# A change to a kernel

A Trainium2 kernel in raw Bass. Each change is traced through the code before it is run; then its result is given, and at the end why.

## The inputs

From the reference program:

~~~python
D_MODEL = 1024
BATCH = 1
SEQ = 256
DEPTH = 2
N_A_LAYERS = DEPTH // 2
N_B_LAYERS = DEPTH - N_A_LAYERS
N_DENSE_LAYERS = (DEPTH + 1) // 2
N_MOE_LAYERS = DEPTH // 2
SB_HEADS = 16
SB_HEAD_DIM = D_MODEL // SB_HEADS
MLA_HEADS = 16
Q_LORA_RANK = 384
KV_LORA_RANK = 256
QK_NOPE_DIM = 64
QK_ROPE_DIM = 32
V_HEAD_DIM = 64
ROPE_THETA = 10000.0
D_FF_DENSE = 2816
N_EXPERTS = 8
TOP_K = 2
D_FF_EXPERT = 3584
Q_BLOCK = 128
EXPERT_BLOCK = 128
EPS = 1e-6
kernel_name = "yoco_stickbreak_mla_moe_trunk"
_drawn_inputs = setup_inputs
def setup_inputs(seed: int = 0) -> dict:
    key = jax.random.key(seed)
    ks = iter(jax.random.split(key, 32))
    def w(shape, fan_in):
        return jax.random.normal(next(ks), shape, jnp.float32) * (fan_in ** -0.5)
    def g(shape):
        return 1.0 + 0.02 * jax.random.normal(next(ks), shape, jnp.float32)
    sb_w = SB_HEADS * SB_HEAD_DIM
    return {
        "x": jax.random.normal(next(ks), (BATCH, SEQ, D_MODEL), jnp.float32),
        "g_mix": g((DEPTH, D_MODEL)),
        "g_ffn": g((DEPTH, D_MODEL)),
        "sb_w_qkv": w((N_A_LAYERS, D_MODEL, 3 * sb_w), D_MODEL),
        "sb_w_o": w((N_A_LAYERS, sb_w, D_MODEL), sb_w),
        "kv_g_src": g((D_MODEL,)),
        "kv_w_a": w((D_MODEL, KV_LORA_RANK + QK_ROPE_DIM), D_MODEL),
        "kv_g_a": g((KV_LORA_RANK,)),
        "kv_w_b": w((KV_LORA_RANK, MLA_HEADS * (QK_NOPE_DIM + V_HEAD_DIM)), KV_LORA_RANK),
        "kv_g_k_nope": g((QK_NOPE_DIM,)),
        "kv_g_k_pe": g((QK_ROPE_DIM,)),
        "mla_w_q_a": w((N_B_LAYERS, D_MODEL, Q_LORA_RANK), D_MODEL),
        "mla_g_q_a": g((N_B_LAYERS, Q_LORA_RANK)),
        "mla_w_q_b": w((N_B_LAYERS, Q_LORA_RANK, MLA_HEADS * (QK_NOPE_DIM + QK_ROPE_DIM)), Q_LORA_RANK),
        "mla_g_q_nope": g((N_B_LAYERS, QK_NOPE_DIM)),
        "mla_g_q_pe": g((N_B_LAYERS, QK_ROPE_DIM)),
        "mla_w_o": w((N_B_LAYERS, MLA_HEADS * V_HEAD_DIM, D_MODEL), MLA_HEADS * V_HEAD_DIM),
        "ffn_w_gate": w((N_DENSE_LAYERS, D_MODEL, D_FF_DENSE), D_MODEL),
        "ffn_w_up": w((N_DENSE_LAYERS, D_MODEL, D_FF_DENSE), D_MODEL),
        "ffn_w_down": w((N_DENSE_LAYERS, D_FF_DENSE, D_MODEL), D_FF_DENSE),
        "moe_w_router": w((N_MOE_LAYERS, D_MODEL, N_EXPERTS), D_MODEL),
        "moe_b_router": 0.01 * jax.random.normal(next(ks), (N_MOE_LAYERS, N_EXPERTS), jnp.float32),
        "moe_w_gate": w((N_MOE_LAYERS, N_EXPERTS, D_MODEL, D_FF_EXPERT), D_MODEL),
        "moe_w_up": w((N_MOE_LAYERS, N_EXPERTS, D_MODEL, D_FF_EXPERT), D_MODEL),
        "moe_w_down": w((N_MOE_LAYERS, N_EXPERTS, D_FF_EXPERT, D_MODEL), D_FF_EXPERT),
    }
def setup_inputs(seed=0):
    import zlib
    import numpy as np
    out = dict(_drawn_inputs(seed))
    spreads = {}
    factors = {'kv_g_src': 8.0,
     'kv_g_a': 6.13,
     'kv_g_k_nope': 8.0,
     'kv_g_k_pe': 8.0,
     'mla_g_q_a': 6.618,
     'mla_g_q_nope': 8.0,
     'mla_g_q_pe': 8.0,
     'moe_b_router': 101.207}
    for name, (base, spread) in spreads.items():
        noise = np.random.default_rng([zlib.crc32(name.encode()), seed]).standard_normal(out[name].shape)
        drawn = base * np.exp(spread * noise) if base else spread * noise
        out[name] = __import__('jax').numpy.asarray(drawn.astype(out[name].dtype))
    for name, factor in factors.items():
        out[name] = (out[name] * factor).astype(out[name].dtype)
    return out
~~~

## The kernel

This version passes the check below. Parts that the changes do not touch are left out, as marked.

~~~python
from contextlib import ExitStack
import concourse.bass as bass
from concourse import mybir
ALL = slice(None)
F32 = mybir.dt.float32
F32R = mybir.dt.float32r
I32 = mybir.dt.int32
U32 = mybir.dt.uint32
ALU = mybir.AluOpType
ACT = mybir.ActivationFunctionType
AXX = mybir.AxisListType.X
P = 128
D = 1024
S = 256
T = S // P
KD = D // P
HEADS = 16
HD = 64
ROPE = 32
QK = HD + ROPE
RQ = 384
RKV = 256
FD = 2816
FT = FD // P
FE = 3584
NE = 8
CH = 512
NC = FE // CH
EPS = 1e-6
# ... lines 30 to 35 stand in the diff
G_MIX0, G_FFN0, G_KV, G_MIX1, G_FFN1, G_KVA, G_QA, G_KN, G_QN = 0, 8, 16, 24, 32, 40, 42, 45, 46
NG = 47
# ... lines 38 to 75 left out
def build(nc, x_d, gains_d, gpe_d, rope_d, gffn1_d, wr_d, br_d, w, eg, eu, ed, out_d):
    pre = plan(w)
    NPRE = len(pre)
    first = {}
# ... lines 80 to 82 left out
    NI = len(item_units)
    assert NI % RAW == 0 and NI % HI == 0 and NI % LO == 0
    with ExitStack() as ctx:
# ... lines 86 to 98 left out
        def sem(name):
            return ctx.enter_context(nc.semaphore(name))
# ... lines 101 to 104 left out
        xs = put("xs", [P, T, D])
        xTh = put("xTh", [P, KD, S], F32R)
        xTl = put("xTl", [P, KD, S], F32R)
        ident = put("ident", [P, P])
        ones = put("ones", [P, P])
        before = put("before", [P, P])
# ... lines 111 to 120 left out
        eps = put("eps", [P, 1])
        one = put("one", [P, 1])
        ss = put("ss", [P, 4])
        rt = put("rt", [P, 4])
# ... lines 125 to 144 left out
        kva, qa = put("kva", [P, T, RKV + ROPE], off=o), put("qa", [P, T, RQ], off=o + 2304)
# ... lines 146 to 153 left out
        (gbc, iota, onehot, ST, xgh, xgl, sl, hb, hTh, hTl, ysb, lg, mv, mi, ix, is1, is2, msk, gte, pex, ged,
         posm, cnt, rank, sel, slot, gt, ef, junk, tab) = lay(
            ("gbc", [P, D], F32), ("iota", [P, P], F32), ("onehot", [P, T, P], F32), ("ST", [P, S], F32),
            ("xgh", [P, KD, P], F32R), ("xgl", [P, KD, P], F32R), ("sl", [P, 2, CH], F32), ("hb", [P, 2, CH], F32),
            ("hTh", [P, 2, CH], F32R), ("hTl", [P, 2, CH], F32R), ("ysb", [P, D], F32),
# ... lines 159 to 172 stand in the diff
        spm_ready, expo_ready, att_exp, att_ready = sem("spm_ready"), sem("expo_ready"), sem("att_exp"), sem("att_ready")
        oT_raw, oTh_ready, oT_ready = sem("oT_raw"), sem("oTh_ready"), sem("oT_ready")
        x_added = sem("x_added")
        silu_ready, h_ready, fTh_ready, fT_ready = (sem("silu_ready"), sem("h_ready"),
                                                              sem("fTh_ready"), sem("fT_ready"))
        low_out, low_scaled, lowT_raw, lowTh_ready, lowT_ready = (
            sem("low_out"), sem("low_scaled"), sem("lowT_raw"), sem("lowTh_ready"), sem("lowT_ready"))
        kvb_out, qb_out = sem("kvb_out"), sem("qb_out")
        kq_normed, kqT_raw, qT_out, kT_out = sem("kq_normed"), sem("kqT_raw"), sem("qT_out"), sem("kT_out")
        sc_ready, max_ready, p_exp, p_ready = sem("sc_ready"), sem("max_ready"), sem("p_exp"), sem("p_ready")
        pT_raw, pT_ready, mask_ready = sem("pT_raw"), sem("pT_ready"), sem("mask_ready")
# ... lines 184 to 195 stand in the diff
                n *= s
            return n
# ... lines 198 to 203 left out
        class Units:
            def __init__(self, one_unit):
                self.n, self.one_unit = 0, one_unit
            def until(self, n):
                while self.n < min(n, NPRE):
                    self.one_unit(self.n, self.n, unit_floats(self.n))
                    self.n += 1
# ... lines 211 to 216 stand in the diff
                dst = shape_unit(raw[u % RAW], size(dims), *dims)
                if isinstance(src, list):
                    for m, part in enumerate(src):
                        sp.dma_start(dst[:, :, m, :], part).then_inc(raw_landed[u % RAW], 16)
                else:
                    sp.dma_start(dst, src).then_inc(raw_landed[u % RAW], 16)
            def load_item(j, e):
                for i, (kind, c, q) in enumerate(item_units):
                    s = (NPRE + i) % RAW
                    sp.wait_ge(lo_ready, j * NI + (NPRE + i - RAW + 1))
# ... lines 227 to 238 left out
            sp.wait_ge(route_ready, 1)
            over = sp.value_load(tab[0:1, 1:2], min_val=0, max_val=OVER)
            with sp.If(over > 0):
# ... lines 242 to 248 stand in the diff
        def landed(eng, u, j=None):
            s = u % RAW
            tails = sum(pre[v][0] == "tail" for v in range(s, min(u + 1, NPRE), RAW))
            uses = 16 * (u // RAW + 1 + tails)
# ... lines 253 to 259 stand in the diff
            def round_unit(u, n, floats, j=None):
                landed(act, n, j)
                if j is None and u >= HI:
                    act.wait_ge(units_used, u - HI + 1)
                elif j is not None:
                    act.wait_ge(units_used, j * NI + (n - HI + 1))
                act.activation(hi[n % HI][:, 0:floats], raw[n % RAW][:, 0:floats], ACT.Copy).then_inc(hi_ready, 1)
            units = Units(round_unit)
# ... lines 268 to 273 stand in the diff
                    if n:
                        act.wait_ge(units_used, norm_after[n])
                    for k in (2 * b, 2 * b + 1):
                        got = act.activation(xTh[:, k, :], ps[:, 4 + b, (k % 2) * S:(k % 2 + 1) * S], ACT.Copy,
                                             scale=gains[:, g + k:g + k + 1])
# ... lines 279 to 286 stand in the diff
                act.wait_ge(units_used, first["qkv"] + 2 * c + 2)
                b = 4 * (c % 2)
                if c < 4:
                    dst = (qT if c < 2 else kT)[:, 4 * (c % 2):4 * (c % 2) + 4, :]
                    act.activation(dst, ps[:, b:b + 4, 0:S], ACT.Copy, scale=HD ** -0.5 if c < 2 else 1.0).then_inc(qkv_out, 1)
                else:
                    act.activation(v1[:, :, (c - 4) * CH:(c - 3) * CH], ps[:, b:b + T, :], ACT.Copy).then_inc(qkv_out, 1)
            def log_part(h):
# ... lines 295 to 297 left out
                act.activation(ln_[:, h % 4, :], ab[:, h % 4, :], ACT.Exp, scale=-1.0).then_inc(act_done, 1)
                act.wait_ge(act_done, 2 * h + 2)
                act.activation(ln_[:, h % 4, :], ln_[:, h % 4, :], ACT.Ln, bias=one[:]).then_inc(lnp_ready, 1)
# ... lines 301 to 303 left out
            def head_out(layer, p):
                act.wait_ge(oT_raw, 8 * layer + p + 1)
                act.activation(xTh[:, p, :], ps[:, 4 + p % 2, 0:S], ACT.Copy).then_inc(oTh_ready, 1)
            for i in range(HEADS + 4):
                if i < HEADS:
                    log_part(i)
                if 2 <= i < HEADS + 2:
                    att_part(i - 2)
# ... lines 312 to 318 stand in the diff
                nt = 4 if c < 5 else 2
                last = first["gate"] + 4 * c + (3 if c < 5 else 1)
                units.until(last + 4)
                act.wait_ge(units_used, last + 1)
                if c:
                    act.wait_ge(h_ready, c)
                b = 4 * (c % 2)
# ... lines 326 to 338 stand in the diff
                                     scale=gains[:, G_KVA + k:G_KVA + k + 1])
            got.then_inc(lowTh_ready, 1)
            for q in range(2):
                units.until(first["kvb"] + q + 4)
                act.wait_ge(units_used, first["kvb"] + q + 1)
                for n in range(2):
                    for t in range(T):
# ... lines 346 to 349 left out
                        act.activation(kf[:, t, hs, 0:HD], src[:, :, 0:HD], ACT.Copy).then_inc(kvb_out, 1)
            norm_transposed(3, G_MIX1)
# ... lines 352 to 358 stand in the diff
                                     scale=gains[:, G_QA + k:G_QA + k + 1])
            got.then_inc(lowTh_ready, 1)
            for q in range(3):
                units.until(first["qb"] + q + 4)
                act.wait_ge(units_used, first["qb"] + q + 1)
# ... lines 364 to 372 stand in the diff
                act.activation(qT2[0:QK, 2 * g:2 * g + 2, :], ps[0:QK, (2 * g) % 8, :].rearrange("p (h s) -> p h s", h=2),
                               ACT.Copy, scale=gains[0:QK, G_QN:G_QN + 1]).then_inc(qT_out, 1)
            scale = float(QK) ** -0.5
            def p_part(h):
                act.wait_ge(max_ready, h + 1)
                act.activation(pm[:, h % 4, 0:P], pm[:, h % 4, 0:P], ACT.Exp, scale=scale, bias=nm[:, h, 0:1],
                               accum_out=sm[:, h, 0:1]).then_inc(p_exp, 1)
                act.activation(pm[:, h % 4, P:384], pm[:, h % 4, P:384], ACT.Exp, scale=scale, bias=nm[:, h, 1:2],
                               accum_out=sm[:, h, 1:2]).then_inc(p_exp, 1)
            def pt_part(h):
                act.wait_ge(pT_raw, h + 1)
                act.activation(pt[:, h % 4, :], ps[:, 6 + h % 2, 0:384], ACT.Copy).then_inc(pT_ready, 1)
            for i in range(HEADS + 4):
                if i < HEADS:
                    p_part(i)
                if 2 <= i < HEADS + 2:
                    pt_part(i - 2)
# ... lines 390 to 427 stand in the diff
            def after(ins):
                steps[0] += 1
                ins.then_inc(dve_done, 1)
                dve.wait_ge(dve_done, steps[0])
            def subtract_unit(u, n, floats, j=None):
                dve.wait_ge(hi_ready, n + 1 if j is None else j * NI + (n + 1))
                dve.tensor_tensor(lo[n % LO][:, 0:floats], raw[n % RAW][:, 0:floats],
                                  hi[n % HI][:, 0:floats].bitcast(F32), ALU.subtract).then_inc(lo_ready, 1)
            units = Units(subtract_unit)
            def reciprocal_root(k, cols):
# ... lines 438 to 447 stand in the diff
            def norm_transposed(n, g):
                for b in range(4):
                    dve.wait_ge(xTh_ready, 4 * n + b + 1)
                    for k in (2 * b, 2 * b + 1):
                        got = dve.scalar_tensor_tensor(
                            out=xTl[:, k, :], in0=ps[:, 4 + b, (k % 2) * S:(k % 2 + 1) * S], scalar=gains[:, g + k:g + k + 1],
                            in1=xTh[:, k, :].bitcast(F32), op0=ALU.mult, op1=ALU.subtract)
# ... lines 455 to 465 stand in the diff
            dve.tensor_tensor(wrl[:], wr[:], wrh[:].bitcast(F32), ALU.subtract).then_inc(wr_ready, 1)
            normalise(1)
# ... lines 468 to 471 left out
            def softplus_part(h):
                dve.wait_ge(lnp_ready, h + 1)
                dve.scalar_tensor_tensor(out=spb[:, h % 4, :], in0=ps[:, h % 4, 0:384], scalar=0.0, in1=ln_[:, h % 4, :],
                                         op0=ALU.max, op1=ALU.add).then_inc(sp_ready, 1)
            def head_out(layer, p):
                dve.wait_ge(oTh_ready, 8 * layer + p + 1)
                dve.tensor_tensor(xTl[:, p, :], ps[:, 4 + p % 2, 0:S], xTh[:, p, :].bitcast(F32),
                                  ALU.subtract).then_inc(oT_ready, 1)
# ... lines 480 to 489 left out
            for c in range(6):
# ... lines 491 to 496 left out
                b = 4 * (c % 2)
                dve.tensor_tensor(hm[:, 0:nt, :], sg[:, 0:nt, :], ps[:, b:b + nt, S:2 * S], ALU.mult).then_inc(h_ready, 1)
# ... lines 499 to 507 stand in the diff
            for t in range(T):
                after(dve.tensor_tensor_reduce(ra[:].rearrange("p h r -> p (h r)")[:, 0:RKV], kva[:, t, 0:RKV], kva[:, t, 0:RKV],
# ... lines 510 to 512 left out
            dve.engine_nop().then_inc(sumsq_ready, 1)
            reciprocal_root(4, 4)
            for t in range(T):
                dve.tensor_scalar(kva[:, t, 0:RKV], kva[:, t, 0:RKV], rs[:, t:t + 1], None, ALU.mult).then_inc(low_scaled, 1)
                after(dve.scalar_tensor_tensor(out=ra[:, t, :], in0=kva[:, t, RKV:RKV + ROPE], scalar=rs[:, 2 + t:3 + t],
                                               in1=gpe[:, 0, :], op0=ALU.mult, op1=ALU.mult))
            def rotate(dst, src, other, t, heads):
                cos = rope[:, t, 0, :].unsqueeze(1).to_broadcast([P, heads, ROPE])
                sin = rope[:, t, 1, :].unsqueeze(1).to_broadcast([P, heads, ROPE])
                half = ROPE // 2
# ... lines 523 to 550 left out
            dve.engine_nop().then_inc(sumsq_ready, 1)
            reciprocal_root(5, T)
            for t in range(T):
                dve.tensor_scalar(qa[:, t, :], qa[:, t, :], rs[:, t:t + 1], None, ALU.mult).then_inc(low_scaled, 1)
# ... lines 555 to 557 left out
            dve.engine_nop().then_inc(sumsq_ready, 1)
# ... lines 559 to 566 left out
            dve.wait_ge(rms_ready, 6)
# ... lines 568 to 576 left out
            dve.engine_nop().then_inc(sumsq_ready, 1)
            dve.wait_ge(rms_ready, 7)
# ... lines 579 to 586 left out
            for g in range(8):
                dve.wait_ge(kqT_raw, 2 * g + 2)
                dve.tensor_scalar(kT2[0:QK, 2 * g:2 * g + 2, :],
                                  ps[0:QK, (2 * g + 1) % 8, :].rearrange("p (h s) -> p h s", h=2),
                                  gains[0:QK, G_KN:G_KN + 1], None, ALU.mult).then_inc(kT_out, 1)
            dve.wait_ge(mask_ready, 1)
            def max_part(h):
# ... lines 594 to 597 left out
                dve.tensor_scalar(nm[:, h, :], mx[:, h, :], -float(QK) ** -0.5, None, ALU.mult).then_inc(max_ready, 1)
            def share_part(h):
                dve.wait_ge(p_exp, 2 * h + 2)
                after(dve.reciprocal(rc[:, h, :], sm[:, h, :]))
                dve.tensor_scalar(pm[:, h % 4, 0:P], pm[:, h % 4, 0:P], rc[:, h, 0:1], None, ALU.mult).then_inc(p_ready, 1)
                dve.tensor_scalar(pm[:, h % 4, P:384], pm[:, h % 4, P:384], rc[:, h, 1:2], None,
                                  ALU.mult).then_inc(p_ready, 1)
# ... lines 605 to 615 left out
            dve.wait_ge(xT_raw, 20)
# ... lines 617 to 626 left out
            dve.tensor_tensor(ged[:, :, 0], mv[:, :, 1], mv[:, :, 0], ALU.subtract).then_inc(gap_ready, 1)
# ... lines 628 to 631 left out
            dve.tensor_tensor(msk[:], is1[:], is2[:], ALU.add).then_inc(msk_ready, 1)
# ... lines 633 to 647 left out
            for e in range(NE):
                after(dve.tensor_tensor(rank[:, e + 1:e + 2], rank[:, e:e + 1], cnt[:, e:e + 1], ALU.add))
            for r in range(OVER):
# ... lines 651 to 663 stand in the diff
            after(dve.tensor_scalar(ef[:, 0:1], rank[:, NE:NE + 1], float(NE), None, ALU.add))
# ... lines 665 to 706 stand in the diff
                pool.memset(tile[:], value).then_inc(ones_set, 1)
            pool.wait_ge(ones_set, 7)
# ... lines 709 to 713 left out
            pool.affine_select(out=ntri[:], in_=ntri[:], compare_op=ALU.is_ge, fill=0.0, base=0,
                               pattern=[[-1, P]], channel_multiplier=1).then_inc(consts_ready, 1)
# ... lines 716 to 727 left out
            pool.memset(mask[:], 0.0).then_inc(pool_done, 1)
            pool.wait_ge(pool_done, 1)
# ... lines 730 to 736 stand in the diff
        def _(pe):
            def three(out, a, b, start, stop):
                pe.matmul(out, a[0], b[0], start=start, stop=False, skip_group_check=True)
                pe.matmul(out, a[0], b[1], start=False, stop=False, skip_group_check=True)
                return pe.matmul(out, a[1], b[0], start=False, stop=stop, skip_group_check=True)
# ... lines 742 to 754 stand in the diff
            def projection(name, a_h, a_l, tiles, wait_rows):
                for q in range(tiles // 2):
                    wh, wl = split(first[name] + q)
                    for kk in range(2):
                        k = 2 * q + kk
                        wait_rows(k)
                        for t in range(T):
                            for half in range(2):
                                got = three(ps[:, 2 * t + half, :], both(a_h, a_l, ALL, k, slice(t * P, t * P + P)),
                                            both(wh, wl, ALL, kk, slice(half * CH, half * CH + CH)), k == 0, k == tiles - 1)
# ... lines 765 to 777 stand in the diff
                            if c < 4:
                                got = three(ps[:, b + m, 0:S], both(wh, wl, ALL, kk, slice(m * P, m * P + P)),
# ... lines 780 to 783 left out
                    got.then_inc(units_used, 1)
# ... lines 785 to 798 left out
            def v_part(layer, h, values, probs, ready):
                p, r = h // 2, slice(HD * (h % 2), HD * (h % 2) + HD)
                pe.wait_ge(ready, h + 1)
# ... lines 802 to 808 left out
            for i in range(HEADS + 3):
# ... lines 810 to 812 left out
                    sum_part(i - 2)
                if i >= 3:
# ... lines 815 to 821 stand in the diff
                    pe.wait_ge(h_ready, c - 1)
                u0 = first["gate"] + 4 * c
                if c < 5:
# ... lines 825 to 830 stand in the diff
                                    got = three(ps[:, b + m, n * S:(n + 1) * S], both(wh, wl, ALL, kk, slice(m * P, m * P + P)),
                                                both(xTh, xTl, ALL, k, slice(0, S)), k == 0 and n == 0, k == 7)
                            got.then_inc(units_used, 1)
                else:
                    for q in range(2):
                        wh, wl = split(u0 + q)
                        for m in range(2):
                            for kk in range(4):
                                for n in range(2):
                                    k = 4 * q + kk
                                    got = three(ps[:, b + m, n * S:(n + 1) * S], both(wh, wl, ALL, kk, n, slice(m * P, m * P + P)),
                                                both(xTh, xTl, ALL, k, slice(0, S)), k == 0 and n == 0, k == 7)
                        got.then_inc(units_used, 1)
# ... lines 844 to 853 stand in the diff
                            got = three(ps[:, bank + t, 0:cols], both(a_h, a_l, ALL, k, slice(t * P, t * P + P)),
                                        both(wh, wl, ALL, kk, slice(0, cols)), k == 0, k == 7)
                    got.then_inc(units_used, 1)
            def low_transposed(src, tiles, scaled):
                pe.wait_ge(low_scaled, scaled)
                for k in range(tiles):
                    for t in range(T):
# ... lines 861 to 867 stand in the diff
                wh, wl = split(first["kvb"] + q)
                for n in range(2):
                    for t in range(T):
                        for k in range(2):
                            got = three(ps[:, (4 if q == 0 else 0) + 2 * n + t, :], both(cTh, cTl, ALL, k, slice(t * P, t * P + P)),
                                        both(wh, wl, ALL, k, slice(n * CH, n * CH + CH)), k == 0, k == 1)
# ... lines 874 to 882 stand in the diff
                wh, wl = split(first["qb"] + q)
# ... lines 884 to 889 left out
                got.then_inc(units_used, 1)
# ... lines 891 to 922 left out
            projection("mlo", xTh, xTl, KD, lambda k: pe.wait_ge(oT_ready, 8 + k + 1))
            transpose_x(4)
            pe.wait_ge(xT_ready, 20)
# ... lines 926 to 935 left out
            pe.matmul(ps[:, 1, 2 * NE:3 * NE], ones[:], msk[:, 0, :], start=True, stop=False)
# ... lines 937 to 955 stand in the diff
                    done[0] += 1
                    pe.wait_ge(lo_ready, j * NI + (n + 1))
                    return halves(n, kind)
                def hidden(c, n):
                    for q in range(2):
# ... lines 961 to 964 left out
                        got.then_inc(units_used, 1)
                def turn(c):
                    pe.wait_ge(eh_ready, j * NC + (c + 2))
                    pe.wait_ge(ehT_ready, j * NC + (c + 1))
                    for q in range(2):
                        for k in range(2):
                            i = 2 * q + k
# ... lines 972 to 979 stand in the diff
                        for k in range(2):
# ... lines 981 to 985 left out
                        got.then_inc(units_used, 1)
                for c in range(NC):
                    pe.wait_ge(eh_ready, j * NC + max(c, 1))
# ... lines 989 to 1006 stand in the diff
    ang = np.arange(S, dtype=np.float32)[:, None] * freq[None, :]
# ... lines 1008 to 1037 left out
~~~

## The check

Each version is built for the chip and then run in the instruction-level simulator with its race detector on. The run must end, and the outputs must be finite and agree with the reference within bounds. A version can fail by a data race, a semaphore race, a deadlock, NaN or inf, wrong values, a read of memory that it has not written, or a refusal by the build. The simulator fills memory that was never written with NaN and refuses most reads of bytes that still belong to an earlier tile.

## Change 1, to the kernel above

~~~diff
--- before.py
+++ after.py
@@ -30,6 +30,7 @@
 FAR = 4096.0
 OVER = S * 2 // (P + 1)
 ITEMS = NE + OVER
+FILLS = 7
 NEG = -1e30
 UNIT = 2048
 RAW, HI, LO = 7, 3, 3
@@ -159,14 +160,15 @@
             ("lg", [P, T, NE], F32), ("mv", [P, T, 8], F32), ("mi", [P, T, 8], U32), ("ix", [P, T, 8], F32),
             ("is1", [P, T, NE], F32), ("is2", [P, T, NE], F32), ("msk", [P, T, NE], F32), ("gte", [P, T, NE], F32),
             ("pex", [P, T], F32), ("ged", [P, T, 4], F32), ("posm", [P, T, NE], F32), ("cnt", [P, NE], F32),
-            ("rank", [P, NE + 1], F32), ("sel", [P, OVER, NE], F32), ("slot", [P, T, ITEMS], F32),
-            ("gt", [P, T, ITEMS], F32), ("ef", [P, 8], F32), ("junk", [P, NE], F32), ("tab", [P, 8], I32))
+            ("rank", [P, NE + 1], F32), ("sel", [P, OVER, NE], F32), ("slot", [P, T, ITEMS + 1], F32),
+            ("gt", [P, T, ITEMS + 1], F32), ("ef", [P, 8], F32), ("junk", [P, NE], F32), ("tab", [P, 8], I32))
         ps = ctx.enter_context(nc.psum_tensor("ps", [P, 8, CH], F32))
         raw_landed = [sem(f"raw_landed{i}") for i in range(RAW)]
         hi_ready, lo_ready, units_used = sem("hi_ready"), sem("lo_ready"), sem("units_used")
-        consts_in, x_in, ones_set, consts_ready = sem("consts_in"), sem("x_in"), sem("ones_set"), sem("consts_ready")
+        consts_in, ones_set, consts_ready = sem("consts_in"), sem("ones_set"), sem("consts_ready")
+        x_in = [sem(f"x_in{t}") for t in range(T)]
         dve_done, act_done, pool_done = sem("dve_done"), sem("act_done"), sem("pool_done")
-        sumsq_ready, rms_ready, xs_ready = sem("sumsq_ready"), sem("rms_ready"), sem("xs_ready")
+        sumsq_ready, squares_ready, rms_ready, xs_ready = sem("sumsq_ready"), sem("squares_ready"), sem("rms_ready"), sem("xs_ready")
         xT_raw, xTh_ready, xT_ready = sem("xT_raw"), sem("xTh_ready"), sem("xT_ready")
         qkv_out = sem("qkv_out")
         z_ready, lnp_ready, sp_ready = sem("z_ready"), sem("lnp_ready"), sem("sp_ready")
@@ -184,12 +186,10 @@
         logits_ready, wr_ready, gap_ready, gexp_ready = sem("logits_ready"), sem("wr_ready"), sem("gap_ready"), sem("gexp_ready")
         msk_ready, pos_ready, route_ready, gbc_in, iota_ready = (
             sem("msk_ready"), sem("pos_ready"), sem("route_ready"), sem("gbc_in"), sem("iota_ready"))
-        onehot_ready, gath_ready, xgh_ready, xg_ready, ST_raw, ST_ready = (
-            sem("onehot_ready"), sem("gath_ready"), sem("xgh_ready"), sem("xg_ready"), sem("ST_raw"), sem("ST_ready"))
+        onehot_ready, xgh_ready, aux_filled, aux_read = sem("onehot_ready"), sem("xgh_ready"), sem("aux_filled"), sem("aux_read")
         esilu_ready, eh_ready, ehT_raw, ehTh_ready, ehT_ready = (
             sem("esilu_ready"), sem("eh_ready"), sem("ehT_raw"), sem("ehTh_ready"), sem("ehT_ready"))
-        ysb_ready, back_ready, back_added, out_done = (
-            sem("ysb_ready"), sem("back_ready"), sem("back_added"), sem("out_done"))
+        ysb_ready, out_done = sem("ysb_ready"), sem("out_done")
         def size(dims):
             n = 1
             for s in dims:
@@ -211,6 +211,8 @@
         block = ctx.enter_context(nc.Block())
         @block.sync
         def _(sp):
+            for t in range(T):
+                sp.dma_start(x[:, t, :], x_d[t * P:(t + 1) * P, :]).then_inc(x_in[t], 16)
             for u, (_, dims, src) in enumerate(pre):
                 if u >= RAW:
                     sp.wait_ge(lo_ready, u - RAW + 1)
@@ -242,7 +244,7 @@
                 with sp.Fori(0, over) as r:
                     e = sp.value_load(tab[0:1, bass.ds(r + 2, 1)], min_val=0, max_val=NE - 1)
                     load_item(r + NE, e)
-            sp.wait_ge(back_added, over * 4 + (4 * NE + 1))
+            sp.wait_ge(aux_read, over * FILLS + (NE * FILLS + 6))
             for t in range(T):
                 sp.dma_start(out_d[t * P:(t + 1) * P, :], x[:, t, :]).then_inc(out_done, 16)
             sp.wait_ge(out_done, 16 * T)
@@ -253,7 +255,6 @@
             eng.wait_ge(raw_landed[s], uses if j is None else j * (16 * NI // RAW) + uses)
         @block.scalar
         def _(act):
-            act.dma_start(x[:], x_d.rearrange("(t p) d -> p t d", p=P)).then_inc(x_in, 16)
             for dst, src in ((gains[:], gains_d), (gpe[:], gpe_d), (rope[:], rope_d.rearrange("(t p) a r -> p t a r", p=P)),
                              (wr[:], wr_d.rearrange("(k p) e -> p k e", p=P)), (br[:], br_d.partition_broadcast(P))):
                 act.dma_start(dst, src).then_inc(consts_in, 16)
@@ -268,6 +269,17 @@
             def root(k, cols):
                 act.wait_ge(sumsq_ready, k)
                 act.activation(rt[:, 0:cols], ss[:, 0:cols], ACT.Sqrt, bias=eps[:]).then_inc(rms_ready, 1)
+            def mean_squares(n, k):
+                for t in range(T):
+                    if n:
+                        act.wait_ge(x_added, T * (n - 1) + t + 1)
+                        act.wait_ge(xT_raw, 4 * (n if n < 3 else n))
+                    else:
+                        act.wait_ge(x_in[t], 16)
+                    act.activation(xs[:, t, :], x[:, t, :], ACT.Square, scale=D ** -0.5,
+                                   accum_out=ss[:, t:t + 1]).then_inc(squares_ready, 1)
+                act.wait_ge(squares_ready, T * (n + 1))
+                act.activation(rt[:, 0:T], ss[:, 0:T], ACT.Sqrt, bias=eps[:]).then_inc(rms_ready, 1)
             def norm_transposed(n, g):
                 for b in range(4):
                     act.wait_ge(xT_raw, 4 * n + b + 1)
@@ -279,8 +291,8 @@
                     got.then_inc(xTh_ready, 1)
             act.wait_ge(consts_ready, 1)
             act.wait_ge(consts_in, 16 * 5)
+            mean_squares(0, 1)
             units.until(3)
-            root(1, T)
             norm_transposed(0, G_MIX0)
             for c in range(6):
                 units.until(2 * c + 5)
@@ -312,7 +324,7 @@
                 if i >= 5 and i % 2 == 1:
                     head_out(0, (i - 5) // 2)
             units.until(first["gate"] + 2)
-            root(2, T)
+            mean_squares(1, 2)
             units.until(first["gate"] + 3)
             norm_transposed(1, G_FFN0)
             for c in range(6):
@@ -326,13 +338,14 @@
                 act.activation(sg[:, 0:nt, :], ps[:, b:b + nt, 0:S], ACT.Silu).then_inc(silu_ready, 1)
                 act.wait_ge(h_ready, c + 1)
                 act.activation(fTh[:, 4 * c:4 * c + nt, :], hm[:, 0:nt, :], ACT.Copy).then_inc(fTh_ready, 1)
+            units.until(first["down"] + 11 + 2)
+            mean_squares(2, 3)
             units.until(first["down"] + 11 + 3)
-            root(3, T)
             norm_transposed(2, G_KV)
             units.until(first["kva"] + 1 + 4)
             act.wait_ge(units_used, first["kva"] + 2)
             act.activation(kva[:], ps[:, 0:T, 0:RKV + ROPE], ACT.Copy).then_inc(low_out, 1)
-            root(4, 4)
+            root(1, 4)
             act.wait_ge(lowT_raw, 1)
             for k in range(2):
                 got = act.activation(cTh[:, k, :], ps[:, 2, k * S:(k + 1) * S], ACT.Copy,
@@ -352,7 +365,7 @@
             units.until(first["qa"] + 1 + 4)
             act.wait_ge(units_used, first["qa"] + 2)
             act.activation(qa[:], ps[:, 0:T, 0:RQ], ACT.Copy).then_inc(low_out, 1)
-            root(5, T)
+            root(2, T)
             act.wait_ge(lowT_raw, 2)
             for k in range(3):
                 got = act.activation(aTh[:, k, :], ps[:, 2 + k // 2, (k % 2) * S:(k % 2 + 1) * S], ACT.Copy,
@@ -364,9 +377,9 @@
                 b = 2 * (q % 2) + 4
                 flat = q2[:].rearrange("p t h d -> p t (h d)")
                 act.activation(flat[:, :, q * CH:(q + 1) * CH], ps[:, b:b + T, :], ACT.Copy).then_inc(qb_out, 1)
-            act.wait_ge(sumsq_ready, 6)
+            act.wait_ge(sumsq_ready, 3)
             act.activation(r16[:, 0:2, :], s16[:, 0:2, :], ACT.Sqrt, bias=eps[:]).then_inc(rms_ready, 1)
-            act.wait_ge(sumsq_ready, 7)
+            act.wait_ge(sumsq_ready, 4)
             act.activation(r16[:, 0:4, :], s16[:, 0:4, :], ACT.Sqrt, bias=eps[:]).then_inc(rms_ready, 1)
             for g in range(8):
                 act.wait_ge(kqT_raw, 2 * g + 1)
@@ -390,38 +403,48 @@
                 if i >= 5 and i % 2 == 1:
                     head_out(1, (i - 5) // 2)
             units.until(NPRE)
-            root(8, T)
+            mean_squares(3, 8)
             act.dma_start(gbc[:], gffn1_d.partition_broadcast(P)).then_inc(gbc_in, 16)
             norm_transposed(4, G_FFN1)
             act.wait_ge(gap_ready, 1)
             act.activation(pex[:], ged[:, :, 0], ACT.Exp).then_inc(gexp_ready, 1)
             act.wait_ge(route_ready, 1)
             items = act.value_load(tab[0:1, 0:1], min_val=NE, max_val=ITEMS)
-            act.nop().then_inc(ysb_ready, 1)
+            def gather_hi(half, fill, n, j):
+                act.wait_ge(aux_filled, fill)
+                if n is not None:
+                    act.wait_ge(units_used, n)
+                act.activation(xgh[:, 4 * half:4 * half + 4, :], ps[:, 7, :].rearrange("p (k s) -> p k s", s=P),
+                               ACT.Copy).then_inc(xgh_ready, 1)
+            def take_y(n):
+                act.wait_ge(units_used, n)
+                act.activation(ysb[:], ps[:, 4:6, :].rearrange("p b n -> p (b n)"), ACT.Copy).then_inc(ysb_ready, 1)
+            for half in range(2):
+                gather_hi(half, half + 1, None, None)
             with act.Fori(0, items) as j:
                 done = [0]
                 def item_until(n):
                     while done[0] < n:
                         round_unit(None, NPRE + done[0], UNIT, j)
                         done[0] += 1
-                item_until(3)
-                act.wait_ge(gath_ready, j + 1)
-                act.activation(xgh[:], ps[:, 6:8, :].rearrange("p b (k s) -> p (b k) s", s=P), ACT.Copy).then_inc(xgh_ready, 1)
                 def h_hi(c):
                     act.wait_ge(ehT_raw, j * NC + (c + 1))
                     act.activation(hTh[:, c % 2, :], ps[:, 6, :], ACT.Copy).then_inc(ehTh_ready, 1)
+                item_until(2)
+                take_y(j * NI + NPRE)
                 for c in range(NC):
                     if c:
-                        item_until(6 * c + 3)
+                        item_until(6 * c + 2)
                         h_hi(c - 1)
-                    item_until(6 * c + 5 if c else 7)
+                    item_until(6 * c + 4 if c else 6)
                     act.wait_ge(units_used, j * NI + (NPRE + (6 * c + 2 if c else 4)))
                     act.wait_ge(eh_ready, j * NC + max(c, 1))
                     act.activation(sl[:, c % 2, :], ps[:, 2 * (c % 2), :], ACT.Silu).then_inc(esilu_ready, 1)
+                gather_hi(0, j * FILLS + 8, j * NI + (NPRE + 38), j)
                 item_until(NI)
                 h_hi(NC - 1)
-                act.wait_ge(units_used, j * NI + (NPRE + NI))
-                act.activation(ysb[:], ps[:, 4:6, :].rearrange("p b n -> p (b n)"), ACT.Copy).then_inc(ysb_ready, 1)
+                gather_hi(1, j * FILLS + 9, None, j)
+            take_y(items * NI + NPRE)
         @block.vector
         def _(dve):
             steps = [0]
@@ -438,10 +461,6 @@
                 dve.wait_ge(rms_ready, k)
                 after(dve.reciprocal(rs[:, 0:cols], rt[:, 0:cols]))
             def normalise(k):
-                for t in range(T):
-                    got = dve.tensor_tensor_reduce(xs[:, t, :], x[:, t, :], x[:, t, :], 1.0 / D, 0.0, ALU.mult, ALU.add,
-                                                   ss[:, t:t + 1])
-                got.then_inc(sumsq_ready, 1)
                 reciprocal_root(k, T)
                 for t in range(T):
                     dve.tensor_scalar(xs[:, t, :], x[:, t, :], rs[:, t:t + 1], None, ALU.mult).then_inc(xs_ready, 1)
@@ -455,11 +474,11 @@
                     got.then_inc(xT_ready, 1)
             def add_projection(n, name, count):
                 dve.wait_ge(units_used, first[name] + count)
-                dve.tensor_tensor(x[:].rearrange("p t d -> p (t d)"), x[:].rearrange("p t d -> p (t d)"),
-                                  ps[:, 0:4, :].rearrange("p b n -> p (b n)"), ALU.add).then_inc(x_added, 1)
-                dve.wait_ge(x_added, n + 1)
+                for t in range(T):
+                    dve.tensor_tensor(x[:, t, :], x[:, t, :], ps[:, 2 * t:2 * t + 2, :].rearrange("p b n -> p (b n)"),
+                                      ALU.add).then_inc(x_added, 1)
+                dve.wait_ge(x_added, T * (n + 1))
             dve.wait_ge(consts_ready, 1)
-            dve.wait_ge(x_in, 16)
             dve.wait_ge(consts_in, 16 * 5)
             dve.tensor_copy(wrh[:], wr[:]).then_inc(wr_ready, 1)
             dve.wait_ge(wr_ready, 1)
@@ -499,9 +518,10 @@
                 dve.wait_ge(fTh_ready, c + 1)
                 dve.tensor_tensor(fTl[:, 4 * c:4 * c + nt, :], hm[:, 0:nt, :], fTh[:, 4 * c:4 * c + nt, :].bitcast(F32),
                                   ALU.subtract).then_inc(fT_ready, 1)
-            units.until(first["down"] + 11 + 3)
+            units.until(first["down"] + 11 + 2)
             add_projection(1, "down", 11)
             normalise(3)
+            units.until(first["down"] + 11 + 3)
             norm_transposed(2, G_KV)
             units.until(first["kva"] + 1 + 4)
             dve.wait_ge(low_out, 1)
@@ -651,13 +671,16 @@
                 after(dve.scalar_tensor_tensor(out=sel[:, r, :], in0=rank[:, 0:NE], scalar=float(r), in1=cnt[:],
                                                op0=ALU.is_equal, op1=ALU.mult))
             after(dve.tensor_copy(slot[:, :, 0:NE], posm[:]))
-            after(dve.tensor_copy(gt[:, :, 0:NE], gte[:]))
+            after(dve.memset(slot[:, :, ITEMS:], -1.0))
+            after(dve.memset(gt[:, :, 0:1], 0.0))
+            after(dve.memset(ST[:], 0.0))
+            after(dve.tensor_copy(gt[:, :, 1:NE + 1], gte[:]))
             for r in range(OVER):
                 for t in range(T):
                     after(dve.tensor_tensor_reduce(junk[:], posm[:, t, :], sel[:, r, :], 1.0, -float(P), ALU.mult, ALU.add,
                                                    slot[:, t, NE + r:NE + r + 1]))
                     after(dve.tensor_tensor_reduce(junk[:], gte[:, t, :], sel[:, r, :], 1.0, 0.0, ALU.mult, ALU.add,
-                                                   gt[:, t, NE + r:NE + r + 1]))
+                                                   gt[:, t, NE + r + 1:NE + r + 2]))
                 after(dve.tensor_tensor_reduce(junk[:], iota8[:], sel[:, r, :], 1.0, 0.0, ALU.mult, ALU.add,
                                                ef[:, 2 + r:3 + r]))
             after(dve.tensor_copy(ef[:, 1:2], rank[:, NE:NE + 1]))
@@ -665,42 +688,58 @@
             dve.tensor_copy(tab[:, 0:2 + OVER], ef[:, 0:2 + OVER]).then_inc(route_ready, 1)
             dve.wait_ge(route_ready, 1)
             items = dve.value_load(tab[0:1, 0:1], min_val=NE, max_val=ITEMS)
-            for counts_from_one in (eh_ready, ehT_ready, back_added):
+            for counts_from_one in (eh_ready, ehT_ready):
                 dve.nop().then_inc(counts_from_one, 1)
+            def build_onehot(col):
+                for t in range(T):
+                    got = dve.tensor_scalar(onehot[:, t, :], iota[:], slot[:, t, col], None, ALU.is_equal)
+                got.then_inc(onehot_ready, 1)
+            def gather_lo(half, ready, fill):
+                dve.wait_ge(xgh_ready, ready)
+                dve.tensor_tensor(xgl[:, 4 * half:4 * half + 4, :], ps[:, 7, :].rearrange("p (k s) -> p k s", s=P),
+                                  xgh[:, 4 * half:4 * half + 4, :].bitcast(F32), ALU.subtract).then_inc(aux_read, 1)
+            def add_back(n, fill, col):
+                t, half = n // 2, n % 2
+                dve.wait_ge(aux_filled, fill)
+                xo = x[:, t, half * CH:(half + 1) * CH]
+                dve.scalar_tensor_tensor(out=xo, in0=ps[:, 7, :], scalar=gt[:, t, col], in1=xo,
+                                         op0=ALU.mult, op1=ALU.add).then_inc(aux_read, 1)
+            build_onehot(slice(0, 1))
+            for half in range(2):
+                gather_lo(half, half + 1, half + 1)
             with dve.Fori(0, items) as j:
-                for t in range(T):
-                    got = dve.tensor_scalar(onehot[:, t, :], iota[:], slot[:, t, bass.ds(j, 1)], None, ALU.is_equal)
-                got.then_inc(onehot_ready, 1)
                 done = [0]
                 def item_until(n):
                     while done[0] < n:
                         subtract_unit(None, NPRE + done[0], UNIT, j)
                         done[0] += 1
-                item_until(3)
-                dve.wait_ge(xgh_ready, j + 1)
-                dve.tensor_tensor(xgl[:], ps[:, 6:8, :].rearrange("p b (k s) -> p (b k) s", s=P), xgh[:].bitcast(F32),
-                                  ALU.subtract).then_inc(xg_ready, 1)
-                dve.wait_ge(ST_raw, j + 1)
-                dve.tensor_copy(ST[:], ps[:, 4, 0:S]).then_inc(ST_ready, 1)
                 def h_lo(c):
                     dve.wait_ge(ehTh_ready, j * NC + (c + 1))
                     dve.tensor_tensor(hTl[:, c % 2, :], ps[:, 6, :], hTh[:, c % 2, :].bitcast(F32),
                                       ALU.subtract).then_inc(ehT_ready, 1)
                 for c in range(NC):
                     if c:
-                        item_until(6 * c + 3)
+                        item_until(6 * c + 2)
                         h_lo(c - 1)
-                    item_until(6 * c + 5 if c else 7)
+                    else:
+                        item_until(4)
+                    if c < 2:
+                        add_back(2 * c, j * FILLS + (3 + 2 * c), bass.ds(j, 1))
+                    if c == 2:
+                        dve.wait_ge(aux_filled, j * FILLS + 7)
+                        dve.tensor_copy(ST[:], ps[:, 7, 0:S]).then_inc(aux_read, 1)
+                        build_onehot(bass.ds(j + 1, 1))
+                    item_until(6 * c + 4 if c else 6)
                     dve.wait_ge(esilu_ready, j * NC + (c + 1))
                     dve.tensor_tensor(hb[:, c % 2, :], sl[:, c % 2, :], ps[:, 2 * (c % 2) + 1, :], ALU.mult).then_inc(eh_ready, 1)
+                    if c < 2:
+                        add_back(2 * c + 1, j * FILLS + (4 + 2 * c), bass.ds(j, 1))
+                gather_lo(0, j * 2 + 3, None)
                 item_until(NI)
                 h_lo(NC - 1)
-                for n in range(4):
-                    t, half = n // 2, n % 2
-                    dve.wait_ge(back_ready, j * 4 + (n + 1))
-                    xo = x[:, t, half * CH:(half + 1) * CH]
-                    dve.scalar_tensor_tensor(out=xo, in0=ps[:, 6 + n % 2, :], scalar=gt[:, t, bass.ds(j, 1)], in1=xo,
-                                             op0=ALU.mult, op1=ALU.add).then_inc(back_added, 1)
+                gather_lo(1, j * 2 + 4, None)
+            for n in range(4):
+                add_back(n, items * FILLS + (3 + n), bass.ds(items, 1))
         @block.gpsimd
         def _(pool):
             for tile, value in ((ident, 0.0), (ones, 1.0), (before, 1.0), (ntri, -1.0), (nones, -1.0), (eps, EPS), (one, 1.0)):
@@ -730,7 +769,7 @@
             v = mask[:].rearrange("p (b n) -> p b n", b=3)[:, 0:3:2, :]
             pool.affine_select(out=v, in_=v, compare_op=ALU.is_ge, fill=NEG, base=0,
                                pattern=[[0, 2], [-1, P]], channel_multiplier=1).then_inc(mask_ready, 1)
-            pool.wait_ge(x_added, 3)
+            pool.wait_ge(x_added, 3 * T)
             pool.iota(iota[:], pattern=[[1, P]], base=0, channel_multiplier=0,
                       allow_small_or_imprecise_dtypes=True).then_inc(iota_ready, 1)
         @block.tensor
@@ -742,13 +781,13 @@
             def both(h, l, *at):
                 return h[at], l[at]
             def transpose_x(n):
-                pe.wait_ge(xs_ready, 2 * (n if n < 3 else n - 1) + 2)
-                for b in range(4):
-                    for k in (2 * b, 2 * b + 1):
-                        for t in range(T):
-                            o = (k % 2) * S + t * P
-                            got = pe.transpose(ps[:, 4 + b, o:o + P], xs[:, t, k * P:(k + 1) * P], ident[:])
-                    got.then_inc(xT_raw, 1)
+                for t in range(T):
+                    pe.wait_ge(xs_ready, T * (n if n < 3 else n - 1) + t + 1)
+                    for k in range(KD):
+                        o = (k % 2) * S + t * P
+                        got = pe.transpose(ps[:, 4 + k // 2, o:o + P], xs[:, t, k * P:(k + 1) * P], ident[:])
+                        if t == T - 1 and k % 2:
+                            got.then_inc(xT_raw, 1)
             def split(u):
                 pe.wait_ge(lo_ready, u + 1)
                 return halves(u)
@@ -765,13 +804,13 @@
                     got.then_inc(units_used, 1)
             pe.wait_ge(consts_ready, 1)
             transpose_x(0)
-            pe.wait_ge(xT_ready, 4)
             for c in range(6):
                 b = 4 * (c % 2)
                 if c >= 2:
                     pe.wait_ge(qkv_out, c - 1)
                 for q in range(2):
                     wh, wl = split(first["qkv"] + 2 * c + q)
+                    pe.wait_ge(xT_ready, 2 * q + 2)
                     for m in range(4 if c < 4 else T):
                         for kk in range(4):
                             k = 4 * q + kk
@@ -815,7 +854,6 @@
                     v_part(0, i - 3, lambda t, h: v1[:, t, h * HD:(h + 1) * HD], att, att_ready)
             projection("sbo", xTh, xTl, KD, lambda k: pe.wait_ge(oT_ready, k + 1))
             transpose_x(1)
-            pe.wait_ge(xT_ready, 8)
             for c in range(6):
                 b = 4 * (c % 2)
                 if c >= 2:
@@ -825,6 +863,7 @@
                     for n in range(2):
                         for q in range(2):
                             wh, wl = split(u0 + 2 * n + q)
+                            pe.wait_ge(xT_ready, 4 + 2 * q + 2)
                             for m in range(4):
                                 for kk in range(4):
                                     k = 4 * q + kk
@@ -844,10 +883,10 @@
             pe.wait_ge(h_ready, 5)
             projection("down", fTh, fTl, FT, lambda k: pe.wait_ge(fT_ready, k // 4 + 1))
             transpose_x(2)
-            pe.wait_ge(xT_ready, 12)
-            def low(name, cols, a_h, a_l, bank):
+            def low(name, cols, a_h, a_l, bank, norm):
                 for q in range(2):
                     wh, wl = split(first[name] + q)
+                    pe.wait_ge(xT_ready, 4 * norm + 2 * q + 2)
                     for t in range(T):
                         for kk in range(4):
                             k = 4 * q + kk
@@ -861,7 +900,7 @@
                         o = (k % 2) * S + t * P
                         got = pe.transpose(ps[:, 2 + k // 2, o:o + P], src[:, t, k * P:(k + 1) * P], ident[:])
                 got.then_inc(lowT_raw, 1)
-            low("kva", RKV + ROPE, xTh, xTl, 0)
+            low("kva", RKV + ROPE, xTh, xTl, 0, 2)
             low_transposed(kva, 2, 2)
             pe.wait_ge(lowT_ready, 1)
             for q in range(2):
@@ -874,9 +913,8 @@
                 got.then_inc(units_used, 1)
             pe.wait_ge(kvb_out, 4)
             transpose_x(3)
-            pe.wait_ge(xT_ready, 16)
             pe.wait_ge(kvb_out, 8)
-            low("qa", RQ, xTh, xTl, 0)
+            low("qa", RQ, xTh, xTl, 0, 3)
             low_transposed(qa, 3, 4)
             pe.wait_ge(lowT_ready, 2)
             for q in range(3):
@@ -937,19 +975,26 @@
             pe.matmul(ps[:, 1, 2 * NE:3 * NE], ones[:], msk[:, 1, :], start=False, stop=True).then_inc(pos_ready, 1)
             pe.wait_ge(route_ready, 1)
             items = pe.value_load(tab[0:1, 0:1], min_val=NE, max_val=ITEMS)
+            def gather(half, fill, onehots):
+                if fill is not None:
+                    pe.wait_ge(aux_read, fill)
+                pe.wait_ge(onehot_ready, onehots)
+                for kk in range(4):
+                    k = 4 * half + kk
+                    for t in range(T):
+                        got = pe.matmul(ps[:, 7, kk * P:(kk + 1) * P], xs[:, t, k * P:(k + 1) * P], onehot[:, t, :],
+                                        start=t == 0, stop=t == T - 1)
+                got.then_inc(aux_filled, 1)
+            def back(n, fill, ys):
+                t, half = n // 2, n % 2
+                pe.wait_ge(aux_read, fill)
+                pe.wait_ge(ysb_ready, ys)
+                pe.matmul(ps[:, 7, :], ST[:, t * P:(t + 1) * P], ysb[:, half * CH:(half + 1) * CH],
+                          start=True, stop=True).then_inc(aux_filled, 1)
+            gather(0, None, 1)
+            gather(1, 1, 1)
             with pe.Fori(0, items) as j:
-                pe.wait_ge(onehot_ready, j + 1)
-                pe.wait_ge(back_added, j * 4 + 1)
-                for k in range(KD):
-                    for t in range(T):
-                        got = pe.matmul(ps[:, 6 + k // 4, (k % 4) * P:(k % 4 + 1) * P], xs[:, t, k * P:(k + 1) * P],
-                                        onehot[:, t, :], start=t == 0, stop=t == T - 1)
-                got.then_inc(gath_ready, 1)
-                pe.wait_ge(ysb_ready, j + 1)
-                for t in range(T):
-                    got = pe.transpose(ps[:, 4, t * P:(t + 1) * P], onehot[:, t, :], ident[:])
-                got.then_inc(ST_raw, 1)
-                pe.wait_ge(xg_ready, j + 1)
+                pe.wait_ge(aux_read, j * FILLS + 2)
                 done = [0]
                 def item_split(kind):
                     n = NPRE + done[0]
@@ -972,8 +1017,6 @@
                             got = pe.transpose(ps[:, 6, i * P:(i + 1) * P], hb[:, c % 2, 2 * P * q + k:2 * P * (q + 1):2], ident[:])
                     got.then_inc(ehT_raw, 1)
                 def down(c):
-                    if c == 0:
-                        pe.wait_ge(ST_ready, j + 1)
                     pe.wait_ge(ehT_ready, j * NC + (c + 2))
                     for q in range(2):
                         wh, wl = item_split("down")
@@ -989,18 +1032,25 @@
                     hidden(c, 0)
                     if c:
                         turn(c - 1)
+                    if c < 2:
+                        back(2 * c, j * FILLS + (2 + 2 * c), j + 1)
+                    if c == 2:
+                        pe.wait_ge(aux_read, j * FILLS + 6)
+                        for t in range(T):
+                            got = pe.transpose(ps[:, 7, t * P:(t + 1) * P], onehot[:, t, :], ident[:])
+                        got.then_inc(aux_filled, 1)
+                    if c == NC - 1:
+                        gather(0, j * FILLS + 7, j + 2)
                     hidden(c, 1)
+                    if c < 2:
+                        back(2 * c + 1, j * FILLS + (3 + 2 * c), j + 1)
                     if c:
                         down(c - 1)
                 turn(NC - 1)
+                gather(1, j * FILLS + 8, j + 2)
                 down(NC - 1)
-                pe.wait_ge(ysb_ready, j + 2)
-                for n in range(4):
-                    t, half = n // 2, n % 2
-                    if n >= 2:
-                        pe.wait_ge(back_added, j * 4 + n)
-                    pe.matmul(ps[:, 6 + n % 2, :], ST[:, t * P:(t + 1) * P], ysb[:, half * CH:(half + 1) * CH],
-                              start=True, stop=True).then_inc(back_ready, 1)
+            for n in range(4):
+                back(n, items * FILLS + (2 + n), items + 1)
 def rope_table():
     import numpy as np
     freq = np.float32(10000.0) ** (-np.arange(0, ROPE, 2, dtype=np.float32) / np.float32(ROPE))
~~~

### Trace

1. Hunks in order.
   - `FILLS = 7` is added.
   - `slot` and `gt` grow from 11 to 12 columns (`OVER` = 512 // 129 = 3, `ITEMS` = 11).
   - Semaphores: `x_in` becomes a list, `squares_ready`, `aux_filled` and `aux_read` appear, and the gather, ST and back semaphores go.
   - SP loads `x` in two DMAs, and its final wait moves to `aux_read`.
   - ACT gains `mean_squares` (writes `xs`, `ss`, `rt`), and `root` counts are renumbered.
   - ACT's item loop gains `gather_hi` (bank 7) and `take_y` (banks 4, 5).
   - DVE loses its sums in `normalise`, splits `add_projection` by t, shifts `gt` by one column, and zeroes `ST`.
   - DVE's item loop is pipelined through bank 7.
   - Pool waits for `3 * T`.
   - PE reorders `transpose_x`, waits for `xT_ready` per q, and uses bank 7 for gather, back and ST.

2. Counts of `rms_ready`. ACT increments in the order ms0, ms1, ms2, `root(1,4)`, `root(2,T)`, two r16 roots, ms3: values 1 to 8. DVE waits for 1, (2), 3, 4, 5, 6, 7 and later 8. The call with 2 is in left-out lines and was not altered. `sumsq_ready` now comes only from the four `engine_nop` lines, and ACT waits for 1, 2, 3, 4. The counts agree.

3. Does `mean_squares` overwrite `xs` while PE still transposes it?
   - n=1 waits `xT_raw` 4 and n=2 waits 8: right.
   - n=3 waits 12, although `transpose_x(3)` ends at 16. That looks short. The same step first waits `x_added` ≥ 5, which DVE raises only after `units_used` reaches the end of "mlo". PE issues that projection after `transpose_x(3)`, and the Trainium skill's TensorE page says matmuls complete in program order, so the transposes have finished.

4. `ss` and `rt`. The two accumulations are followed by `act.wait_ge(squares_ready, T * (n + 1))`: 2, 4, 6, 8, so Sqrt reads landed values. DVE overwrites `ss` for kva after `rms_ready` 3. DVE's Square-to-normalise overwrite of `xs` is also behind `rms_ready`. With the DVE wait on `x_in` gone, DVE first reads `x` after `rms_ready` 1, which follows ACT's waits on both `x_in[t]`. `eps` is covered by `consts_ready` before `mean_squares(0, 1)`.

5. `add_projection`: t reads banks 2t and 2t+1, matching `ps[:, 2 * t + half, :]` in the projection. `x_added` runs 1..6. ACT's wait T*(n-1)+t+1 gives 1,2 / 3,4 / 5,6. Pool's 6 is the last.
   Could `transpose_x(1)` start at t=0 while DVE adds t=1? Both adds precede `normalise` through `x_added`, and the transposes use banks 4 to 7 anyway.

6. `transpose_x` increments at t=1, k=1,3,5,7, when banks 4, 5, 6, 7 each hold both halves. ACT and DVE read bank 4 while PE writes bank 5: different banks.
   qkv c=0, q=0 waits `xT_ready` 2 (k 0..3) and q=1 waits 4. c=1 writes banks 4 to 7 after that 4, so no reader remains. Gate gives 6 and 8, and `low` gives 10, 12 and 14, 16. Banks 0 to 3 serve the first of each. Ordered.

7. "down" units: ACT index down+12 waits `units_used` down+10, reachable without x. Index down+13 waits down+11, which ms2 has already required. DVE's moved `until` mirrors it. No cycle.

8. Bank 7 ledger. Prologue gathers fill 1, 2. Item j: back 0..3 fill 7j+3..7j+6, the ST transpose 7j+7, gathers 7j+8 and 7j+9. Each writer waits for `aux_read` one lower: 7j+2, +3, +4, +5, +6, +7, +8. DVE reads each once: four `add_back`, the ST copy, two `gather_lo`. The epilogue ends at 7*items+6. For over=0 SP waits 62 = 8*7+6; for over=3, 83 = 11*7+6. ACT reads bank 7 only in `gather_hi`, and DVE waits `xgh_ready` (1, 2, then 2j+3, 2j+4) before its own read, so the two never read it together.

9. Unit indices in an item: c=0 takes 0..3, c≥1 hidden takes 6c-2..6c+1, down(c-1) 6c+2, 6c+3, and down(6) 40, 41. Does `gather_hi(0)` overwrite `xgh` in use? It waits NPRE+38, after hidden(6,1) units 36, 37. `gather_lo(0)` follows through `xgh_ready`, and half 1 follows on the same ACT queue. No reader of `xgh` or `xgl` is left.

10. Early trip, looking for a cycle. ACT makes units 0, 1, then `take_y` waits j*42+NPRE, which the last `down(6)` raises (on the first trip, the last unit of "mlo"). DVE `item_until(4)` needs index 3, which needs unit 0 used; PE hidden(0,0) does it. back 0 needs `ysb_ready` j+1, already given by `take_y`. DVE then has lo 4, PE runs hidden(0,1), and back 1 waits 7j+3, given by `add_back(0)`. DVE's `item_until(6)` needs unit 2 used. ACT's silu needs four units. DVE adds 1, then `item_until(8)`, needing unit 4; PE's hidden(1,0) uses units 4, 5, already in lo. back 2 needs 7j+4, already done. hidden(1,1) needs lo 8, made before `h_lo(0)`. The chain advances.

11. c=2: DVE `item_until(14)` needs unit 10 used, hidden(2,0) supplies it, turn(1) feeds `h_lo(1)`, then 7j+6 is met by `add_back(3)`. Last trip: gather(0) waits 7j+7 and onehot j+2, both from c=2. hidden(6,1), down(5) with lo 40, then turn(6) with `eh_ready` 7j+8. gather(1) waits `gather_lo(0)`, whose ACT partner needs only unit count 38. DVE then does 42, `h_lo(6)`, and `gather_lo(1)` last. Down(6) waits `h_lo(6)`, ahead of it. No cycle found.

12. Reuse. `ysb` is rewritten only after `units_used` of the full item, and PE issued its backs earlier. Banks 4, 5 are read by `take_y` before down(0), because back 0's `ysb_ready` wait precedes it on PE. `ST` is replaced after `aux_filled` 7j+7, hence after back 3 has read it. `onehot` is rebuilt after the same count, when both gathers and the transpose have read it. h_hi's one-unit-earlier placement is safe: turn(c-1), which it awaits, comes after down(c-3) on PE.

13. First trip data. Banks 4, 5 hold `transpose_x(4)` results over all 512 columns, possibly overwritten by unseen router lines; `ST` is zero and `gt` column 0 is zero, so the first back adds 0. `gt[j]` is item j-1's gate, matching the delayed y. Column `items` ≤ 11 fits 12 columns. `slot` column j+1 at the last trip is -1, or -128 for an unused overflow item: an all-zero onehot, gathered but never used.

14. Operand rules: bank 7 writes are 512 fp32, each `add_back` has one PSUM tensor input, and GpSimd gains no PSUM operand. The same `x` slice is updated one item later behind an `aux_filled` that PE raised after waiting on `aux_read`, so DVE's read-after-write is ordered. `slot` and `gt` together grow by 16 bytes, before any rounding up; the total cannot be formed.

15. Weighing: no fault was reached. The riskiest new access is `gather_hi(0)` overwriting `xgh` during an item, closed by `j * NI + (NPRE + 38)`; the short `xT_raw` count of step 3 is closed by `x_added`. The forecast is a pass, with residual doubt in the left-out lines.

Verdict before the run: it passes the check (chance of passing: 86 in 100).

### Result

The version passed the check.

## Why change 1 passed

A near version deadlocked:

~~~text
DeadlockException: Deadlock detected!
simulate(): machine quiescent with 41 timeline(s) still parked — deadlock:
  core 0 I-1260: parked on SemWait { wait: SyncWait { sync_type: semaphore, id: 136, ant_name: Some("x_added"), wait_mode: sem_ge_imm, wait_value: Some(3), wait_reg: None }, receive_overhead_ns: 4 }
  core 0 I-2058: parked on SemWait { wait: SyncWait { sync_type: semaphore, id: 107, ant_name: Some("hi_ready"), wait_mode: sem_ge_imm, wait_value: Some(52), wait_reg: None }, receive_overhead_ns: 7 }
[cut]
~~~

From that version to this one:

~~~diff
--- before.py
+++ after.py
@@ -519,7 +519,8 @@
                 dve.tensor_tensor(fTl[:, 4 * c:4 * c + nt, :], hm[:, 0:nt, :], fTh[:, 4 * c:4 * c + nt, :].bitcast(F32),
                                   ALU.subtract).then_inc(fT_ready, 1)
-            units.until(first["down"] + 11 + 3)
+            units.until(first["down"] + 11 + 2)
             add_projection(1, "down", 11)
             normalise(3)
+            units.until(first["down"] + 11 + 3)
             norm_transposed(2, G_KV)
             units.until(first["kva"] + 1 + 4)
~~~

What broke the near version is the order at the end of the "down" projection. ACT runs `units.until(first["down"] + 11 + 2)`, then `mean_squares(2, 3)`, and only then rounds one unit more. That function first waits for `x_added` 3, which DVE raises in `add_projection(1, "down", 11)`.

The near version had DVE run `units.until(first["down"] + 11 + 3)` before that projection. The units give `first["down"]` = 12 + 4 + 22 = 38, so DVE's last subtraction there is unit 51, which waits for `hi_ready` 52. ACT has rounded 51 units (0 to 50) and rounds unit 51 only after `mean_squares`. The message shows both halves: a wait for `x_added` 3 and one for `hi_ready` 52. It names no engines, but these lines fit both values.

The passing version stops DVE at `units.until(first["down"] + 11 + 2)`, whose last wait is `hi_ready` 51. It then adds the projection, normalises, and subtracts unit 51 afterwards. The rule comes from the code: DVE may not require, before it raises `x_added`, a unit that ACT rounds only after awaiting it.

The bank 7 pipeline holds by its ledger: each writer after the first waits for the `aux_read` of the fill before.

The trace in hindsight. The forecast was right. Step 7 decided the `first["down"]` point: "DVE's moved `until` mirrors it." It is brief, and does not say that one unit more would close a cycle, but its counts hold. Steps 8 to 11 count bank 7 and the units correctly.

One statement is false. Step 14 says "Bank 7 writes are 512 fp32": the ST fill is two transposes of 128 columns, 256 in all, and a gather fill is eight matmuls of 128 columns each. No conclusion changes.

Step 3 rests partly on left-out DVE lines for "mlo", and step 2 on the unseen waits for 2 and 8. The pass settles these for the simulator; a chip run is not run.

To carry over. When a reduction that feeds a wait moves from one engine to another, check that the engine raising that wait's semaphore does not first require a streamed unit which the waiting engine prepares only after the wait.
